# A change to a kernel

A Trainium2 kernel in raw Bass. Each change is traced through the code before it is run; then its result is given, and at the end why.

## The inputs

From the reference program:

~~~python
D_MODEL = 1024
BATCH = 1
SEQ = 512
DEPTH = 2
HEAD_DIM = 64
DIFF_W = (D_MODEL * 3 // 8)
DELTA_W = (D_MODEL * 3 // 8)
CONV_CH = D_MODEL - DIFF_W - DELTA_W
DIFF_HEADS = DIFF_W // HEAD_DIM
DIFF_DIM = HEAD_DIM // 2
DELTA_HEADS = DELTA_W // HEAD_DIM
CONV_WIDTH = 31
SHORT_CONV = 3
CHUNK = 64
Q_BLOCK = 128
D_FF = 4 * D_MODEL
IN_W = 2 * CONV_CH + 3 * DIFF_W + 4 * DELTA_W + 4 * DELTA_HEADS
NORM_EPS = 1e-6
N_EVEN = (DEPTH + 1) // 2
N_ODD = DEPTH // 2
MIX_WIDTH = 1024
A_GROUPS = 4
A_GROUP_DIM = 128
A_WIDTH = A_GROUPS * A_GROUP_DIM
CHUNK_2 = 128
SGU_LN_EPS = 1e-5
B_HEADS = 8
B_HEAD_DIM = 64
B_WIDTH = B_HEADS * B_HEAD_DIM
DECAY_LORA = 64
ICLR_LORA = 64
GATE_LORA = 128
B_IN = 3 * B_WIDTH + DECAY_LORA + ICLR_LORA + GATE_LORA
RWKV_GN_EPS = 64e-5
IN0 = 2 * A_WIDTH + B_IN
C_HEADS = 8
C_KV_HEADS = 2
C_GROUP = C_HEADS // C_KV_HEADS
C_HEAD_DIM = 64
C_WIDTH = C_HEADS * C_HEAD_DIM
KV_WIDTH = C_KV_HEADS * C_HEAD_DIM
N_BRANCH = 3
CMP_LEN = 32
SLC_BLK = 64
def setup_inputs(seed=0):
    out = dict(first_inputs(seed))
    for name, value in second_inputs(seed + 1).items():
        if name != "x":
            out[name + "_2"] = value
    return out
def setup_inputs(seed=0):
    import zlib
    import numpy as np
    out = dict(_drawn_inputs(seed))
    spreads = {}
    factors = {'conv_ln_b': 3.538,
     'sgu_ln_b_2': 8.0,
     'rwkv_w2_2': 6.028,
     'rwkv_gn_b_2': 7.045,
     'nsa_cmp_pos_k_2': 8.0,
     'nsa_cmp_pos_v_2': 5.627,
     'nsa_cmp_k_w1_2': 3.498,
     'nsa_cmp_k_w2_2': 3.495,
     'moe_router_b_2': 4.997}
    for name, (base, spread) in spreads.items():
        noise = np.random.default_rng([zlib.crc32(name.encode()), seed]).standard_normal(out[name].shape)
        drawn = base * np.exp(spread * noise) if base else spread * noise
        out[name] = jnp.asarray(drawn.astype(out[name].dtype))
    for name, factor in factors.items():
        out[name] = (out[name] * factor).astype(out[name].dtype)
    return out
~~~

## The kernel

This version passes the check below. Parts that the changes do not touch are left out, as marked.

~~~python
from contextlib import ExitStack, contextmanager
import math
import numpy as np
import concourse.bass as bass
# ... lines 5 to 10 stand in the diff
P = 128
SEQ = 512
D_MODEL = 1024
KD = D_MODEL // P
TT = SEQ // P
DEPTH = 2
HEAD = 64
# ... lines 18 to 23 left out
DELTA_HEADS = DELTA_W // HEAD
CONV_CH = D_MODEL - DIFF_W - DELTA_W
CONV_T = CONV_CH // P
CONV_WIDTH = 31
SHORT_CONV = 3
D_FF = 4 * D_MODEL
# ... lines 30 to 42 left out
E_U, E_R, E_K, E_V, E_WA, E_G = 0, 4, 8, 12, 16, 17
# ... lines 44 to 46 left out
C_HEADS = 8
# ... lines 48 to 51 left out
CMP_LEN = 32
CMP_STRIDE = 16
N_CMP = (SEQ - CMP_LEN) // CMP_STRIDE + 1
CMP_HIDDEN = 256
ROT_DIM = HEAD // 4
ROPE_THETA = 500000.0
D_WIDTH = 512
TMO = 2 * KV_WIDTH + C_HEADS * N_BRANCH
O_Q, O_KC, O_VC, O_KS, O_KW, O_BG, O_CG, O_HD = 0, 4, 5, 6, 8, 10, 14, 18
UTO = 22
N_EXPERTS = 8
# ... lines 63 to 68 stand in the diff
class Columns:
    def __init__(self):
        self.at, self.size = {}, 0
    def add(self, name, n):
        self.at[name] = (self.size, n)
        self.size += n
        return self
    def __call__(self, tensor, name, i=None, n=1):
        first, size = self.at[name]
        if i is None:
            return tensor[:, first:first + size]
        return tensor[:, first + i:first + i + n]
CONST = Columns()
for _name, _n in [("ident", P), ("ones", P), ("pair_ones", P), ("rot", P),
                  ("lower_in", P), ("upper_in", P), ("upper_strict", P), ("neg_lower_strict", P),
# ... lines 84 to 91 stand in the diff
                  ("subln", 1), ("delta_conv", 3 * PAIRS1 * SHORT_CONV), ("delta_norm", 1)]:
    VEC1.add(_name, _n)
VECE = Columns()
for _name, _n in [("norm_mix", KD), ("norm_ffn", KD), ("mu", 14), ("w0", RW_PAIRS), ("a0", RW_PAIRS),
# ... lines 96 to 98 left out
for _name, _n in [("norm_mix", KD), ("norm_ffn", KD), ("final", KD), ("pos_k", CMP_LEN), ("pos_v", CMP_LEN),
                  ("conv", (D_WIDTH // P) * 3)]:
    VECO.add(_name, _n)
class Steps:
    def __init__(self, engine, sem):
        self.engine, self.sem, self.count, self.open = engine, sem, {}, set()
    def did(self, instruction, sem=None):
        sem = self.sem if sem is None else sem
        self.count[sem] = self.count.get(sem, 0) + 1
        self.open.add(sem)
        return instruction.then_inc(sem, 1)
    def settle(self):
        for sem in [s for s in self.count if s in self.open]:
            self.engine.wait_ge(sem, self.count[sem])
        self.open = set()
@contextmanager
def phase(nc, *names):
    sems = [nc.alloc_semaphore(f"{n}_{nc.next_id()}") for n in names]
    with nc.Block() as block:
        yield (block, *sems)
    nc.clear_and_free_semaphores(sems)
    nc.all_engine_barrier()
@contextmanager
def buffers(nc, **shapes):
    with ExitStack() as stack:
        yield [stack.enter_context(nc.sbuf_tensor(f"{n}_{nc.next_id()}", s, F32)) for n, s in shapes.items()]
def rms_norm(nc, mem, source, gain, out, add_to=None):
    with buffers(nc, squares=[P, KD, SEQ], scale=[P, SEQ]) as (squares, scale), phase(
# ... lines 127 to 130 left out
        def _(act):
            for k in range(KD):
                nc.scalar.activation(squares[:, k, :], source[:, k, :], ACT.Square).then_inc(squares_ready, 1)
            act.wait_ge(sum_ready, 1)
            nc.scalar.activation(scale[:, :], total[:, :], ACT.Sqrt, bias=mem.eps[:, 0:1],
                                 scale=1.0 / D_MODEL).then_inc(root_ready, 1)
        @block.tensor
        def _(pe):
            for k in range(KD):
                pe.wait_ge(squares_ready, k + 1)
                last = nc.tensor.matmul(total[:, :], CONST(mem.const, "ones"), squares[:, k, :],
                                        start=(k == 0), stop=(k == KD - 1))
            last.then_inc(sum_ready, 1)
# ... lines 144 to 158 left out
def linear(nc, mem, weights, units, tiles, kt, source, evacuate, on_vector=False, gated=None):
    size = tiles * kt * P
# ... lines 161 to 164 left out
    with phase(nc, *names) as (block, *sems):
        filled, gate_ready = sems[:SLOTS], sems[SLOTS:2 * SLOTS]
        product, taken = sems[2 * SLOTS:2 * SLOTS + n_banks], sems[2 * SLOTS + n_banks:]
# ... lines 168 to 175 left out
        def _(sp):
            def fill(i, s):
                sp.dma_start(mem.ring[:, s, 0:size], weights(i * SLOTS + s)).then_inc(filled[s], 16)
            for s in range(min(SLOTS, units)):
                fill(0, s)
            def refill(i, slots):
                for s in range(slots):
                    sp.wait_ge(product[(s + 1) * tiles - 1], i)
# ... lines 184 to 190 left out
        def _(pe):
            def multiply(i, slots):
                for s in range(slots):
                    pe.wait_ge(filled[s], i * 16 + 16)
                    for j in range(tiles):
                        b = s * tiles + j
                        pe.wait_ge(bank_free[b], i + 1)
                        for k in range(kt):
                            at = (j * kt + k) * P
                            last = nc.tensor.matmul(mem.bank[b][:, :], mem.ring[:, s, at:at + P], source[:, k, :],
                                                    start=(k == 0), stop=(k == kt - 1))
                        last.then_inc(product[b], 1)
            rounds(pe, multiply)
        if gated is not None:
            @block.scalar
            def _(act):
                for s in range(SLOTS):
                    act.sem_inc(gate_ready[s], 1)
                def activate(i, slots):
                    for s in range(slots):
                        act.wait_ge(product[2 * s], i + 1)
# ... lines 212 to 216 left out
            def _(dve):
                for s in range(SLOTS):
                    dve.sem_inc(taken[2 * s + 1], 1)
                def multiply(i, slots):
                    for s in range(slots):
                        dve.wait_ge(product[2 * s + 1], i + 1)
                        dve.wait_ge(gate_ready[s], i + 2)
                        evacuate(mem.bank[2 * s + 1], i * SLOTS + s, gated[:, s, :]).then_inc(taken[2 * s + 1], 1)
# ... lines 225 to 227 left out
        def _(taker):
            for b in range(n_banks):
                taker.sem_inc(taken[b], 1)
            def take(i, slots):
                for b in range(slots * tiles):
                    taker.wait_ge(product[b], i + 1)
                    evacuate(mem.bank[b], i * n_banks + b).then_inc(taken[b], 1)
            rounds(taker, take)
def tile_at(tensor, index):
    return tensor[:, bass.ds(index, 1), :].rearrange("p a n -> p (a n)")
def copy_out(nc, out):
    def evacuate(bank, tile):
        return nc.scalar.activation(tile_at(out, tile), bank[:, :], ACT.Copy)
    return evacuate
# ... lines 242 to 249 left out
        def _(sp):
            sp.dma_start(w[:, 0:KD * cols], weights).then_inc(filled, 16)
        @block.tensor
        def _(pe):
            pe.wait_ge(filled, 16)
            for t in range(TT):
                for k in range(KD):
                    last = nc.tensor.matmul(mem.bank[t][:, 0:cols], source[:, k, t * P:(t + 1) * P],
                                            w[:, k * cols:(k + 1) * cols], start=(k == 0), stop=(k == KD - 1))
                last.then_inc(product, 1)
        @block.scalar
        def _(act):
            for t in range(TT):
                act.wait_ge(product, t + 1)
                nc.scalar.activation(out[:, t, 0:cols], mem.bank[t][:, 0:cols], ACT.Copy).then_inc(taken, 1)
            act.wait_ge(taken, TT)
def squared_relu_mlp(nc, mem, w_up, w_down):
    with buffers(nc, hidden=[P, D_FF // P, SEQ]) as (hidden,):
# ... lines 268 to 270 left out
        with phase(nc, "squared") as (block, squared):
            half = D_FF // P // 2
            @block.vector
            def _(dve):
                for q in range(half):
                    nc.vector.tensor_tensor(hidden[:, q, :], hidden[:, q, :], hidden[:, q, :], ALU.mult)
            @block.scalar
            def _(act):
                for q in range(half, 2 * half):
                    nc.scalar.activation(hidden[:, q, :], hidden[:, q, :], ACT.Square)
        linear(nc, mem, w_down, KD, 1, D_FF // P, hidden, copy_out(nc, mem.h))
def conv_module(nc, mem, vec, u, y):
    half = CONV_WIDTH // 2
    with buffers(nc, padded=[P, CONV_T, SEQ + 2 * half], acc=[P, CONV_T, SEQ], sig=[P, CONV_T, SEQ],
                 squares=[P, CONV_T, SEQ], scale=[P, SEQ]) as (padded, acc, sig, squares, scale), phase(
            nc, "gate_ready", "conv_done", "mean_ready", "centred", "squares_ready", "var_ready",
            "root_ready", "normed", "dve_steps") as (
            block, gate_ready, conv_done, mean_ready, centred, squares_ready, var_ready,
            root_ready, normed, dve_steps):
        total, spread = mem.bank[0], mem.bank[1]
# ... lines 291 to 308 left out
                last = nc.tensor.matmul(total[:, :], CONST(mem.const, "ones"), acc[:, c, :],
                                        start=(c == 0), stop=(c == CONV_T - 1))
# ... lines 311 to 313 left out
                last = nc.tensor.matmul(spread[:, :], CONST(mem.const, "ones"), squares[:, c, :],
                                        start=(c == 0), stop=(c == CONV_T - 1))
# ... lines 316 to 354 left out
    with buffers(nc, prod=[P, 2, DIFF_DIM], dots=[P, 4]) as (prod, dots), phase(
            nc, "dots_ready", "exps_ready", "dve_steps") as (block, dots_ready, exps_ready, dve_steps):
# ... lines 357 to 372 left out
        def _(act):
            act.wait_ge(dots_ready, 1)
            nc.scalar.activation(dots[:, 2:4], dots[:, 0:2], ACT.Exp).then_inc(exps_ready, 1)
# ... lines 376 to 378 left out
    with buffers(nc, coef=[P, 2], dist=[P, TT, SEQ]) as (coef, dist):
# ... lines 380 to 514 left out
GH = 2 * DELTA_HEADS
def delta_gates(nc, mem, gates, tm, cols, rows):
    with buffers(nc, beta=[P, TT, GH], pre=[P, TT, GH], soft=[P, TT, GH], g=[P, TT, GH], rate=[P, GH],
                 run=[P, TT, GH], total=[P, TT, GH]) as (beta, pre, soft, g, rate, run, total), phase(
            nc, "beta_ready", "pre_ready", "soft_ready", "g_ready", "summed", "taken", "row_ready", "row_taken",
            "shifted", "exped", "act_steps", "dve_steps") as (
            block, beta_ready, pre_ready, soft_ready, g_ready, summed, taken, row_ready, row_taken,
            shifted, exped, act_steps, dve_steps):
# ... lines 523 to 574 left out
                nc.tensor.matmul(whole[:, t * GH:(t + 1) * GH], CONST(mem.const, "ones"), g[:, t, :],
                                 start=True, stop=True)
# ... lines 577 to 589 left out
    with buffers(nc, conv=[P, 3, SEQ], taps=[P, 3 * SHORT_CONV], squares=[P, 2, SEQ], scale=[P, 2, SEQ],
                 kk=[P, 2, SEQ], kq=[P, 2, SEQ], decay=[P, 2, SEQ]) as (
            conv, taps, squares, scale, kk, kq, decay), phase(
            nc, "conv_done", "silued", "squared", "summed", "rooted", "normed", "turned", "turned_taken",
            "product", "product_taken", "bounded", "exped", "dve_steps", "act_steps") as (
            block, conv_done, silued, squared, summed, rooted, normed, turned, turned_taken,
# ... lines 596 to 704 left out
    with buffers(nc, joint=[P, count, SEQ]) as (joint,), phase(
            nc, "start", *[f"{w}{n}" for n in range(count) for w in ("through", "joined", "grown", "added")]) as (
            block, start, *sems):
        through, joined, grown, added = sems[0::4], sems[1::4], sems[2::4], sems[3::4]
# ... lines 709 to 757 left out
    with buffers(nc, w=[P, 2, SEQ], qg=[P, 2, SEQ], last=[P, 2, TT], state=[P, 2, HEAD], fresh=[P, 2, 2, P],
                 o=[P, 2, SEQ], squares=[P, SEQ], scale=[P, SEQ], gate=[P, SEQ]) as (
            w, qg, last_decay, state, fresh, o, squares, scale, gate), phase(
            nc, "scaled", "solved", "solved_taken", "rows_exped", "queries", "passed0", "passed1", "fresh0", "fresh1",
            "out0", "out1", "grown0", "grown1", "state0", "state1", "out_taken0", "out_taken1", "summed_dirs",
            "squared", "summed", "rooted", "gate_ready", "dve_steps") as (
# ... lines 764 to 905 left out
        self.full, self.turned = mem.h[:, 0:4, :], mem.h[:, 4:8, :]
        ring = mem.ring[:, :, :].rearrange("p s n -> p (s n)")
        size = 4 * SEQ
        self.neg = ring[:, 0:size].rearrange("p (n s) -> p n s", n=4)
        self.seen = ring[:, size:2 * size].rearrange("p (n s) -> p n s", n=4)
        rows = [ring[:, 2 * size + i * 2 * SEQ:2 * size + (i + 1) * 2 * SEQ] for i in range(4)]
# ... lines 912 to 914 left out
    with buffers(nc, cols=[P, KINDS, TT, GH], rows=[P, GH, SEQ]) as (cols, rows):
# ... lines 916 to 926 left out
    with buffers(nc, mix=[P, A_GROUPS, P], bias=[P, A_GROUPS, P], ln=[P, 2, A_WIDTH], stats=[P, n_stats, 6],
                 moments=[P, n_stats, 2], root=[P, n_stats], shift=[P, n_stats]) as (
            mix, bias, ln, stats, moments, root, shift), phase(
            nc, "loaded", "gelued", "u_ready", "spread", "rooted", "normed", "mixed", "dve_steps") as (
            block, loaded, gelued, u_ready, spread, rooted, normed, mixed, dve_steps):
        @block.sync
        def _(sp):
            sp.dma_start(mix[:, :, :], a["sgu_w"]).then_inc(loaded, 16)
            sp.dma_start(bias[:, :, :], a["sgu_b"].partition_broadcast(P)).then_inc(loaded, 16)
            sp.dma_start(ln[:, :, :], a["sgu_ln"].partition_broadcast(P)).then_inc(loaded, 16)
        @block.scalar
        def _(act):
            for t in range(TT):
                nc.scalar.activation(pv[:, t, :], pv[:, t, :], ACT.Gelu_apprx_tanh).then_inc(gelued, 1)
            for g in range(A_GROUPS):
                nc.scalar.activation(u[:, E_U + g, :], u[:, E_U + g, :], ACT.Gelu_apprx_tanh).then_inc(u_ready, 1)
            act.wait_ge(spread, 1)
            nc.scalar.activation(root[:, :], moments[:, :, 1], ACT.Sqrt, bias=mem.eps[:, 1:2]).then_inc(rooted, 1)
# ... lines 945 to 987 left out
        def _(pe):
            pe.wait_ge(normed, 1)
            for g in range(A_GROUPS):
                for c in range(TT):
                    last = nc.tensor.matmul(mem.bank[g][:, c * P:(c + 1) * P], pv[:, c, groups[g]], mix[:, g, :],
                                            start=True, stop=True)
                last.then_inc(mixed, 1)
# ... lines 995 to 1013 left out
    with buffers(nc, wa2=[P, B_WIDTH], g2=[P, B_WIDTH]) as (wa2, g2), phase(
            nc, "loaded", "inner", "product", "taken", "dve_steps") as (block, loaded, inner, product, taken,
                                                                        dve_steps):
        @block.sync
        def _(sp):
            sp.dma_start(wa2[:, :], a["wa2"]).then_inc(loaded, 16)
            sp.dma_start(g2[:, :], a["g2"]).then_inc(loaded, 16)
# ... lines 1021 to 1047 left out
        def _(dve):
            dve.wait_ge(taken, 3 * RW_PAIRS)
            nc.vector.tensor_scalar(decay[:, :, :], decay[:, :, :], -math.exp(-0.5), None, ALU.mult)
class TimeMix:
    def __init__(self, mem, v, gate, bonus, factor, par):
        self.v, self.gate, self.bonus, self.factor, self.par = v, gate, bonus, factor, par
        ring = mem.ring[:, :, :].rearrange("p s n -> p (s n)")
# ... lines 1055 to 1058 left out
        pairs = [ring[:, (8 + 2 * i) * SEQ:(10 + 2 * i) * SEQ].rearrange("p (n s) -> p n s", n=2) for i in range(4)]
        self.neg, self.key_past, self.key_seen, self.rate_seen = pairs
        self.full, self.turned = mem.h[:, 0:2, :], mem.h[:, 2:4, :]
# ... lines 1062 to 1311 left out
def gated_tile(nc, hidden):
    def evacuate(bank, tile, silu):
        return nc.vector.tensor_tensor(tile_at(hidden, tile), silu, bank[:, :], ALU.mult)
    return evacuate
# ... lines 1316 to 1382 left out
        def _(pe):
            for i, t in enumerate(tiles):
                nc.tensor.matmul(mem.bank[i][:, :], CONST(mem.const, "rot"), u[:, t, :], start=True, stop=True) \
                    .then_inc(rotated, 1)
# ... lines 1387 to 1406 left out
        def _(sp):
            for c in range(C_KV):
                sp.dma_start(first[lanes[c], :, :], w1).then_inc(loaded, 16)
            sp.dma_start(second[:, :, :], w2).then_inc(loaded, 16)
        @block.vector
        def _(dve):
            by_stride = z.rearrange("p (m r) -> p r m", r=CMP_STRIDE)
            for part in range(CMP_LEN // CMP_STRIDE):
                at = pos[:, part * CMP_STRIDE:(part + 1) * CMP_STRIDE].unsqueeze(2)
                nc.vector.tensor_tensor(blocks[:, part * CMP_STRIDE:(part + 1) * CMP_STRIDE, :],
                                        by_stride[:, :, part:part + N_CMP],
                                        at.broadcast_to([P, CMP_STRIDE, N_CMP]), ALU.add).then_inc(blocks_ready, 1)
# ... lines 1419 to 1455 left out
def sparse_attention(nc, mem, rope, u, tm, k_cmp, v_cmp, y):
# ... lines 1457 to 1461 left out
    with nc.Fori(0, C_KV) as kv, nc.Fori(0, C_GROUP // 2) as half, buffers(
# ... lines 1463 to 1480 left out
        def _(act):
# ... lines 1482 to 1500 left out
            for n, (h, t) in enumerate(units):
# ... lines 1502 to 1505 left out
                for branch in (SLC, WIN):
                    i = 2 * n + branch
                    nc.scalar.activation(probs[:, n % 2, branch, 0:width], score_bank(n, branch)[:, 0:width], ACT.Exp,
                                         bias=tops[:, i:i + 1], accum_out=sums[:, i:i + 1]).then_inc(exped, 1)
# ... lines 1510 to 1572 left out
        def _(dve):
# ... lines 1574 to 1590 left out
            mask = CONST(mem.const, "cmp_min").rearrange("p (t n) -> p t n", t=TT)
# ... lines 1592 to 1637 left out
            def weigh(n):
                h, t = units[n]
                width, i = (t + 1) * P, 2 * n
                dve.wait_ge(exped, 2 * n + 2)
# ... lines 1642 to 1679 left out
def lay_out_odd(i, a):
    w = i["o_w_in_2"][0]
    at = C_HEADS * HEAD
# ... lines 1683 to 1701 left out
    a["router_b"] = i["moe_router_b_2"][0]
    a["w_expert"] = np.stack([weight_units(interleaved(g, u), 2)
                              for g, u in zip(i["moe_w_gate_2"][0], i["moe_w_up_2"][0])])
    a["w_expert_down"] = np.stack([weight_units(w, 1) for w in i["moe_w_down_2"][0]])
# ... lines 1706 to 1718 stand in the diff
            sp.dma_start(bias[:, :], a["router_b"].partition_broadcast(P)).then_inc(loaded, 16)
        @block.tensor
        def _(pe):
            pe.wait_ge(loaded, 32)
            for t in range(TT):
                for k in range(KD):
                    last = nc.tensor.matmul(mem.bank[0][:, t * N_EXPERTS:(t + 1) * N_EXPERTS],
                                            mem.h[:, k, t * P:(t + 1) * P],
# ... lines 1727 to 1798 stand in the diff
            return stack.enter_context(nc.sbuf_tensor(name, shape, F32))
        self.x = sb("x_res", [P, KD, SEQ])
        self.h = sb("h_branch", [P, KD, SEQ])
        self.ring = sb("weight_ring", [P, SLOTS, SLOT])
# ... lines 1803 to 1806 left out
def load(nc, *pairs):
    with phase(nc, "loaded") as (block, loaded):
        @block.sync
        def _(sp):
            for to, source in pairs:
                sp.dma_start(to, source).then_inc(loaded, 16)
            sp.wait_ge(loaded, 16 * len(pairs))
def layer_of(array, l):
    one = array[bass.ds(l, 1)]
    names = "abcdefg"[:len(one.shape) - 1]
    return one.rearrange(f"z {' '.join(names)} -> (z {names[0]}) {' '.join(names[1:])}")
def unit_of(array, l=None):
    def weights(u):
        if l is None:
            return array[bass.ds(u, 1)].rearrange("a p n -> (a p) n")
        return array[bass.ds(l, 1), bass.ds(u, 1)].rearrange("z a p n -> (z a p) n")
    return weights
# ... lines 1824 to 1883 left out
def constants():
    i, j = np.arange(P)[:, None], np.arange(P)[None, :]
    c = np.zeros((P, CONST.size), np.float32)
    def put(name, value):
        CONST(c, name)[...] = value
# ... lines 1889 to 1891 left out
    half, d = ROT_DIM // 2, np.arange(P) % HEAD
# ... lines 1893 to 1907 left out
    put("causal_min", np.where(i >= j, 3e38, -BIG))
    put("neg_slopes", -np.asarray(alibi_slopes(DIFF_HEADS), np.float32))
    t = (np.arange(TT)[None, :, None] * P + np.arange(P)[:, None, None])
    seen = (np.arange(N_CMP) * CMP_STRIDE + CMP_LEN - 1)[None, None, :] <= t
# ... lines 1912 to 1919 stand in the diff
        low = (i // (2 * b) == j // (2 * b)) & (i // b % 2 == 1) & (j // b % 2 == 0)
        levels[:, 0, n, :], levels[:, 1, n, :] = low.T, low
    q = (np.arange(TT)[None, :, None] * P + np.arange(P)[:, None, None])
    dist = np.abs(q - np.arange(SEQ)[None, None, :]).astype(np.float32)
    pos = np.arange(SEQ, dtype=np.float32)
    freq = (np.float32(ROPE_THETA) ** (-np.arange(0, ROT_DIM, 2, dtype=np.float32) / np.float32(ROT_DIM))).astype(np.float32)
    angle = pos[:, None] * freq[None, :]
    rope = np.zeros((P, 2, SEQ), np.float32)
    rope[:, 0, :] = 1
# ... lines 1929 to 1935 stand in the diff
    w_in = i["w_in"]
    o_dv, o_g, o_b = 2 * CONV_CH + 2 * DIFF_W, 2 * CONV_CH + 3 * DIFF_W, 2 * CONV_CH + 3 * DIFF_W + 4 * DELTA_W
    fm = np.concatenate([w_in[:, :, :o_dv], w_in[:, :, o_g:o_b]], axis=2)
# ... lines 1939 to 1946 left out
    for l in range(DEPTH):
        def put(name, value):
            VEC1(vec[l], name)[...] = value
# ... lines 1950 to 1957 left out
        put("subln", np.tile(i["diff_subln_w"][l], 2)[:, None])
        put("delta_conv", i["delta_conv_w"][l].reshape(SHORT_CONV, 3 * PAIRS1, P).transpose(2, 1, 0).reshape(P, -1))
        put("delta_norm", np.tile(i["delta_norm_w"][l], 2)[:, None])
# ... lines 1961 to 1967 left out
def kernel(**inputs):
# ... lines 1969 to 1975 left out
    result = run_bass_kernel_spmd(nc, [{f"in_{n}": v for n, v in arrays.items()}], core_ids=[0])
    y = result.results[0]["out"]
    return np.ascontiguousarray(y.transpose(2, 1, 0).reshape(1, SEQ, D_MODEL))
~~~

## The check

Each version is built for the chip and then run in the instruction-level simulator with its race detector on. The run must end, and the outputs must be finite and agree with the reference within bounds. A version can fail by a data race, a semaphore race, a deadlock, NaN or inf, wrong values, a read of memory that it has not written, or a refusal by the build. The simulator fills memory that was never written with NaN and refuses most reads of bytes that still belong to an earlier tile.

## Change 1, to the kernel above

~~~diff
--- before.py
+++ after.py
@@ -5,6 +5,7 @@
 from concourse import mybir
 F32 = mybir.dt.float32
 U32 = mybir.dt.uint32
+I32 = mybir.dt.int32
 ACT = mybir.ActivationFunctionType
 ALU = mybir.AluOpType
 AX_X = mybir.AxisListType.X
@@ -63,6 +64,11 @@
 TOP_K = 2
 EXPERT_DIM = 1408
 EXP_T = EXPERT_DIM // P
+BLOCK = 192
+BLOCK_TILES = -(-BLOCK // P)
+MAX_JOBS = N_EXPERTS + (SEQ * TOP_K - N_EXPERTS) // BLOCK
+UNPICKED = 2.0 ** 14
+EXP_SLOTS = 4
 LEVELS = int(math.log2(P))
 SLOTS = 2
 SLOT = 4096
@@ -84,8 +90,12 @@
                   ("lower_strict_max", P), ("upper_strict_max", P), ("upper_in_min", P), ("lower_in_min", P),
                   ("causal_min", P), ("neg_slopes", DIFF_HEADS),
                   ("cmp_min", TT * N_CMP), ("cmp_one", TT * N_CMP), ("not_first", SEQ),
-                  ("experts", N_EXPERTS), ("eps", 4)]:
+                  ("eps", 4)]:
     CONST.add(_name, _n)
+CONSTM = Columns()
+for _name, _n in [("experts", N_EXPERTS), ("experts_upto", N_EXPERTS * N_EXPERTS), ("jobs", MAX_JOBS + 1),
+                  ("job_slots", MAX_JOBS + 1), ("slots", BLOCK)]:
+    CONSTM.add(_name, _n)
 VEC1 = Columns()
 for _name, _n in [("pre_mix", KD), ("post_mix", KD), ("pre_mlp", KD), ("post_mlp", KD),
                   ("conv_w", CONV_T * CONV_WIDTH), ("conv_b", CONV_T), ("ln_w", CONV_T), ("ln_b", CONV_T),
@@ -1706,13 +1716,25 @@
 def lay_out_second(i, a):
     lay_out_even(i, a)
     lay_out_odd(i, a)
-def route(nc, mem, a, gate, rows):
+def route(nc, mem, a, tokens, job_key, job_gate, job_expert, job_count):
     with buffers(nc, router=[P, KD * N_EXPERTS], bias=[P, N_EXPERTS], logits=[P, TT, N_EXPERTS],
-                 best=[P, TT, 8], place=[P, TT, 8], part=[P, TT, 2], hot=[P, TT, 2, N_EXPERTS]) as (
-            router, bias, logits, best, place, part, hot), nc.sbuf_tensor(
+                 best=[P, TT, 8], place=[P, TT, 8], part=[P, TT, 2], hot=[P, TT, 2, N_EXPERTS],
+                 gate=[P, TT, N_EXPERTS], mask=[P, TT, N_EXPERTS], key=[P, TT, N_EXPERTS],
+                 blocks=[P, N_EXPERTS], upto=[P, N_EXPERTS], first=[P, N_EXPERTS],
+                 table=[P, N_EXPERTS * N_EXPERTS], member=[P, MAX_JOBS + 1, N_EXPERTS],
+                 ended=[P, MAX_JOBS + 1, N_EXPERTS], wide=[P, TT, MAX_JOBS + 1, N_EXPERTS],
+                 wide_gate=[P, TT, MAX_JOBS + 1, N_EXPERTS], expert=[P, MAX_JOBS + 1]) as (
+            router, bias, logits, best, place, part, hot, gate, mask, key, blocks, upto, first, table, member,
+            ended, wide, wide_gate, expert), nc.sbuf_tensor(
             f"order_{nc.next_id()}", [P, TT, 8], U32) as order, phase(
-            nc, "loaded", "product", "ranked", "exped", "gated", "row", "row_taken", "dve_steps") as (
-            block, loaded, product, ranked, exped, gated, row, row_taken, dve_steps):
+            nc, "loaded", "product", "ranked", "exped", "masked", "turned", "turned_taken", "counted",
+            "dve_steps") as (
+            block, loaded, product, ranked, exped, masked, turned, turned_taken, counted, dve_steps):
+        n_rank = TT * N_EXPERTS
+        rank_of = mem.bank[1][:, 0:n_rank].rearrange("p (t e) -> p t e", t=TT)
+        count_of = mem.bank[1][:, n_rank:n_rank + N_EXPERTS]
+        halves = D_MODEL // SEQ
+        turn_banks = 4
         @block.sync
         def _(sp):
             sp.dma_start(router[:, :], a["router"]).then_inc(loaded, 16)
@@ -1727,72 +1749,291 @@
                                             router[:, k * N_EXPERTS:(k + 1) * N_EXPERTS],
                                             start=(k == 0), stop=(k == KD - 1))
             last.then_inc(product, 1)
-            pe.wait_ge(gated, 1)
-            for e in range(N_EXPERTS):
-                if e >= 2:
-                    pe.wait_ge(row_taken, e - 1)
-                for t in range(TT):
-                    last = nc.tensor.matmul(mem.bank[1 + e % 2][:, t * P:(t + 1) * P],
-                                            gate[:, t, e:e + 1].broadcast_to([P, P]), CONST(mem.const, "ident"),
-                                            start=True, stop=True)
-                last.then_inc(row, 1)
+            for t in range(TT):
+                for half in range(halves):
+                    n = t * halves + half
+                    if n >= turn_banks:
+                        pe.wait_ge(turned_taken, n - turn_banks + 1)
+                    for c in range(SEQ // P):
+                        last = nc.tensor.matmul(mem.bank[2 + n % turn_banks][:, c * P:(c + 1) * P],
+                                                mem.h[:, half * (SEQ // P) + c, t * P:(t + 1) * P],
+                                                CONST(mem.const, "ident"), start=True, stop=True)
+                    last.then_inc(turned, 1)
+            pe.wait_ge(masked, 1)
+            for t in range(TT):
+                for s in range(t + 1):
+                    nc.tensor.matmul(mem.bank[1][:, t * N_EXPERTS:(t + 1) * N_EXPERTS],
+                                     CONST(mem.const, "upper_strict" if s == t else "ones"), mask[:, s, :],
+                                     start=(s == 0), stop=(s == t))
+            for s in range(TT):
+                last = nc.tensor.matmul(count_of, CONST(mem.const, "ones"), mask[:, s, :],
+                                        start=(s == 0), stop=(s == TT - 1))
+            last.then_inc(counted, 1)
         @block.scalar
         def _(act):
+            for n in range(TT * halves):
+                t, half = divmod(n, halves)
+                act.wait_ge(turned, n + 1)
+                nc.scalar.activation(tokens[:, t, half * SEQ:(half + 1) * SEQ], mem.bank[2 + n % turn_banks][:, :],
+                                     ACT.Copy).then_inc(turned_taken, 1)
             act.wait_ge(ranked, 1)
             nc.scalar.activation(part[:, :, 1], part[:, :, 1], ACT.Exp).then_inc(exped, 1)
-            for e in range(N_EXPERTS):
-                act.wait_ge(row, e + 1)
-                nc.scalar.activation(rows[:, e, :], mem.bank[1 + e % 2][:, :], ACT.Copy).then_inc(row_taken, 1)
         @block.vector
         def _(dve):
             steps = Steps(dve, dve_steps)
+            v = nc.vector
             dve.wait_ge(product, 1)
-            steps.did(nc.vector.tensor_tensor(
-                logits[:, :, :], mem.bank[0][:, 0:TT * N_EXPERTS].rearrange("p (t e) -> p t e", t=TT),
+            steps.did(v.tensor_tensor(
+                logits[:, :, :], mem.bank[0][:, 0:n_rank].rearrange("p (t e) -> p t e", t=TT),
                 bias[:, :].unsqueeze(1).broadcast_to([P, TT, N_EXPERTS]), ALU.add))
             steps.settle()
             for t in range(TT):
-                steps.did(nc.vector.max(best[:, t, :], logits[:, t, :]))
+                steps.did(v.max(best[:, t, :], logits[:, t, :]))
             steps.settle()
             for t in range(TT):
-                steps.did(nc.vector.max_index(order[:, t, :], best[:, t, :], logits[:, t, :]))
-            steps.settle()
-            steps.did(nc.vector.tensor_copy(place[:, :, :], order[:, :, :]))
-            steps.did(nc.vector.tensor_tensor(part[:, :, 1], best[:, :, 1], best[:, :, 0], ALU.subtract), ranked)
+                steps.did(v.max_index(order[:, t, :], best[:, t, :], logits[:, t, :]))
+            steps.did(v.tensor_tensor(part[:, :, 1], best[:, :, 1], best[:, :, 0], ALU.subtract), ranked)
+            steps.settle()
+            steps.did(v.tensor_copy(place[:, :, :], order[:, :, :]))
             steps.settle()
             for t in range(TT):
                 for c in range(TOP_K):
-                    steps.did(nc.vector.tensor_scalar(hot[:, t, c, :], CONST(mem.const, "experts"),
-                                                      place[:, t, c:c + 1], None, ALU.is_equal))
+                    steps.did(v.tensor_scalar(hot[:, t, c, :], CONSTM(mem.moe_const, "experts"),
+                                              place[:, t, c:c + 1], None, ALU.is_equal))
+            steps.settle()
+            steps.did(v.tensor_tensor(mask[:, :, :], hot[:, :, 0, :], hot[:, :, 1, :], ALU.add), masked)
             dve.wait_ge(exped, 1)
-            steps.did(nc.vector.tensor_scalar(part[:, :, 0], part[:, :, 1], 1.0, None, ALU.add))
-            steps.settle()
-            steps.did(nc.vector.reciprocal(part[:, :, 0], part[:, :, 0]))
-            steps.settle()
-            steps.did(nc.vector.tensor_tensor(part[:, :, 1], part[:, :, 1], part[:, :, 0], ALU.mult))
+            steps.did(v.tensor_scalar(part[:, :, 0], part[:, :, 1], 1.0, None, ALU.add))
+            steps.settle()
+            steps.did(v.reciprocal(part[:, :, 0], part[:, :, 0]))
+            steps.settle()
+            steps.did(v.tensor_tensor(part[:, :, 1], part[:, :, 1], part[:, :, 0], ALU.mult))
             steps.settle()
             for t in range(TT):
-                steps.did(nc.vector.tensor_scalar(gate[:, t, :], hot[:, t, 0, :], part[:, t, 0:1], None, ALU.mult))
+                steps.did(v.tensor_scalar(gate[:, t, :], hot[:, t, 0, :], part[:, t, 0:1], None, ALU.mult))
             steps.settle()
             for t in range(TT):
-                steps.did(nc.vector.scalar_tensor_tensor(out=gate[:, t, :], in0=hot[:, t, 1, :], scalar=part[:, t, 1:2],
-                                                         in1=gate[:, t, :], op0=ALU.mult, op1=ALU.add),
-                          gated if t == TT - 1 else None)
+                steps.did(v.scalar_tensor_tensor(out=gate[:, t, :], in0=hot[:, t, 1, :], scalar=part[:, t, 1:2],
+                                                 in1=gate[:, t, :], op0=ALU.mult, op1=ALU.add))
+            dve.wait_ge(counted, 1)
+            steps.did(v.tensor_scalar(blocks[:, :], count_of, 0.0, None, ALU.is_gt))
+            for more in range(BLOCK, SEQ, BLOCK):
+                steps.settle()
+                steps.did(v.scalar_tensor_tensor(out=blocks[:, :], in0=count_of, scalar=float(more),
+                                                 in1=blocks[:, :], op0=ALU.is_gt, op1=ALU.add))
+            steps.did(v.scalar_tensor_tensor(out=key[:, :, :], in0=rank_of, scalar=UNPICKED, in1=mask[:, :, :],
+                                             op0=ALU.add, op1=ALU.mult))
+            steps.settle()
+            square = table[:, :].rearrange("p (e f) -> p e f", e=N_EXPERTS)
+            steps.did(v.tensor_tensor(square, blocks[:, :].unsqueeze(1).broadcast_to([P, N_EXPERTS, N_EXPERTS]),
+                                      CONSTM(mem.moe_const, "experts_upto").rearrange("p (e f) -> p e f", e=N_EXPERTS),
+                                      ALU.mult))
+            steps.settle()
+            steps.did(v.tensor_reduce(upto[:, :], square, AX_X, ALU.add))
+            steps.settle()
+            steps.did(v.tensor_tensor(first[:, :], upto[:, :], blocks[:, :], ALU.subtract))
+            steps.did(v.tensor_copy(job_count[:, :], upto[:, N_EXPERTS - 1:N_EXPERTS]))
+            by_job = [P, MAX_JOBS + 1, N_EXPERTS]
+            job = CONSTM(mem.moe_const, "jobs").unsqueeze(2).broadcast_to(by_job)
+            steps.did(v.tensor_tensor(ended[:, :, :], job, upto[:, :].unsqueeze(1).broadcast_to(by_job), ALU.is_ge))
+            steps.settle()
+            steps.did(v.tensor_tensor(member[:, :, :], job, first[:, :].unsqueeze(1).broadcast_to(by_job), ALU.is_ge))
+            steps.did(v.tensor_scalar(upto[:, :], first[:, :], float(BLOCK), -UNPICKED, ALU.mult, ALU.add))
+            steps.settle()
+            steps.did(v.tensor_tensor(member[:, :, :], member[:, :, :], ended[:, :, :], ALU.subtract))
+            steps.did(v.tensor_tensor(key[:, :, :], key[:, :, :],
+                                      upto[:, :].unsqueeze(1).broadcast_to([P, TT, N_EXPERTS]), ALU.add))
+            steps.settle()
+            steps.did(v.tensor_tensor(ended[:, :, :], member[:, :, :],
+                                      CONSTM(mem.moe_const, "experts").unsqueeze(1).broadcast_to(by_job), ALU.mult))
+            for t in range(TT):
+                steps.did(v.tensor_tensor(wide[:, t, :, :], member[:, :, :],
+                                          key[:, t, :].unsqueeze(1).broadcast_to(by_job), ALU.mult))
+                steps.did(v.tensor_tensor(wide_gate[:, t, :, :], member[:, :, :],
+                                          gate[:, t, :].unsqueeze(1).broadcast_to(by_job), ALU.mult))
+            steps.settle()
+            steps.did(v.tensor_reduce(expert[:, :], ended[:, :, :], AX_X, ALU.add))
+            steps.did(v.tensor_reduce(job_key[:, :, :], wide[:, :, :, :], AX_X, ALU.add))
+            steps.did(v.tensor_reduce(job_gate[:, :, :], wide_gate[:, :, :, :], AX_X, ALU.add))
+            steps.settle()
+            steps.did(v.tensor_copy(job_expert[:, :], expert[:, :]))
+            steps.did(v.tensor_tensor(job_key[:, :, :], job_key[:, :, :], CONSTM(mem.moe_const, "job_slots").unsqueeze(1)
+                                      .broadcast_to([P, TT, MAX_JOBS + 1]), ALU.subtract))
             steps.settle()
 def mixture(nc, mem, a):
-    with buffers(nc, gate=[P, TT, N_EXPERTS], rows=[P, N_EXPERTS, SEQ]) as (gate, rows):
-        route(nc, mem, a, gate, rows)
-        with nc.Fori(0, N_EXPERTS) as e, buffers(nc, hidden=[P, EXP_T, SEQ], gated=[P, SLOTS, SEQ],
-                                                 out=[P, KD, SEQ]) as (hidden, gated, out):
-            linear(nc, mem, unit_of(a["w_expert"], e), EXP_T, 2, KD, mem.h, gated_tile(nc, hidden), gated=gated)
-            linear(nc, mem, unit_of(a["w_expert_down"], e), KD, 1, EXP_T, hidden, copy_out(nc, out))
-            with phase(nc, "weighted", "dve_steps") as (block, weighted, dve_steps):
-                @block.vector
-                def _(dve):
-                    row = rows[:, bass.ds(e, 1), :].broadcast_to([P, KD, SEQ])
-                    nc.vector.tensor_tensor(out[:, :, :], out[:, :, :], row, ALU.mult).then_inc(weighted, 1)
-                    dve.wait_ge(weighted, 1)
-                    nc.vector.tensor_tensor(mem.x[:, :, :], mem.x[:, :, :], out[:, :, :], ALU.add)
+    j1 = MAX_JOBS + 1
+    with buffers(nc, tokens=[P, TT, D_MODEL], job_key=[P, TT, j1], job_gate=[P, TT, j1],
+                 moe_const=[P, CONSTM.size]) as (tokens, job_key, job_gate, mem.moe_const), \
+            nc.sbuf_tensor(f"job_expert_{nc.next_id()}", [P, j1], I32) as job_expert, \
+            nc.sbuf_tensor(f"job_count_{nc.next_id()}", [P, 1], I32) as job_count:
+        load(nc, (mem.moe_const[:, :], a["moe_const"]))
+        route(nc, mem, a, tokens, job_key, job_gate, job_expert, job_count)
+        run_jobs(nc, mem, a, tokens, job_key, job_gate, job_expert, job_count)
+def run_jobs(nc, mem, a, tokens, job_key, job_gate, job_expert, job_count):
+    pairs, turns = KD // 2, 3 * BLOCK_TILES
+    heights = [min(P, BLOCK - s * P) for s in range(BLOCK_TILES)]
+    names = [f"glu_filled{s}" for s in range(EXP_SLOTS)] + [f"down_filled{s}" for s in range(EXP_SLOTS)]
+    names += ["picks_ready", "weights_ready", "picked", "picked_out", "glu_product", "silu_ready", "hidden_ready",
+              "down_product", "down_out", "turned", "turned_out", "spread", "added"]
+    with buffers(nc, down_ring=[P, EXP_SLOTS, EXP_T * P], picks=[P, TT, BLOCK], weights=[P, TT, BLOCK],
+                 chosen=[P, KD, BLOCK], silu=[P, EXP_SLOTS, BLOCK], hidden=[P, EXP_T, BLOCK],
+                 result=[P, KD, BLOCK], result_rows=[P, BLOCK_TILES, D_MODEL],
+                 spreader=[P, BLOCK_TILES, SEQ]) as (
+            down_ring, picks, weights, chosen, silu, hidden, result, result_rows, spreader), \
+            phase(nc, *names) as (block, *sems):
+        glu_filled, down_filled = sems[:EXP_SLOTS], sems[EXP_SLOTS:2 * EXP_SLOTS]
+        (picks_ready, weights_ready, picked, picked_out, glu_product, silu_ready, hidden_ready, down_product,
+         down_out, turned, turned_out, spread, added) = sems[2 * EXP_SLOTS:]
+        glu_size = 2 * KD * P
+        glu_ring = mem.ring[:, :, :].rearrange("p s (h n) -> p (s h) n", n=glu_size)
+        glu_uses = [len(range(s, EXP_T, EXP_SLOTS)) for s in range(EXP_SLOTS)]
+        down_uses = KD // EXP_SLOTS
+        low, high = mem.bank[:EXP_SLOTS], mem.bank[EXP_SLOTS:]
+        def two(bank):
+            return bank[:, 0:2 * BLOCK].rearrange("p (a n) -> p a n", a=2)
+        def job_loop(engine, body):
+            jobs = engine.value_load(job_count[0:1, 0:1], min_val=1, max_val=MAX_JOBS)
+            with engine.Fori(0, jobs) as j:
+                body(j)
+        @block.sync
+        def _(sp):
+            def job(j):
+                e = sp.value_load(job_expert[0:1, bass.ds(j, 1)], min_val=0, max_val=N_EXPERTS - 1)
+                for u in range(EXP_T):
+                    s = u % EXP_SLOTS
+                    before = u - EXP_SLOTS if u >= EXP_SLOTS else s + (glu_uses[s] - 1) * EXP_SLOTS - EXP_T
+                    sp.wait_ge(glu_product, j * EXP_T + (EXP_T + before + 1))
+                    sp.dma_start(glu_ring[:, s, :], unit_of(a["w_expert"], e)(u)).then_inc(glu_filled[s], 16)
+                for m in range(KD):
+                    s = m % EXP_SLOTS
+                    sp.wait_ge(down_product, j * KD + (KD + m - EXP_SLOTS + 1))
+                    sp.dma_start(down_ring[:, s, :], unit_of(a["w_expert_down"], e)(m)).then_inc(down_filled[s], 16)
+            job_loop(sp, job)
+        @block.tensor
+        def _(pe):
+            pe.sem_inc(glu_product, EXP_T)
+            pe.sem_inc(down_product, KD)
+            pe.sem_inc(turned, turns)
+            def pick():
+                for p in range(pairs):
+                    for k in (2 * p, 2 * p + 1):
+                        for t in range(TT):
+                            last = nc.tensor.matmul(two(low[p])[:, k % 2, :], tokens[:, t, k * P:(k + 1) * P],
+                                                    picks[:, t, :], start=(t == 0), stop=(t == TT - 1))
+                    last.then_inc(picked, 1)
+            pe.wait_ge(picks_ready, 1)
+            pick()
+            def job(j):
+                pe.wait_ge(picked_out, j * pairs + pairs)
+                for u in range(EXP_T):
+                    s = u % EXP_SLOTS
+                    if u < EXP_SLOTS:
+                        pe.wait_ge(added, j * KD + (KD - EXP_SLOTS + u + 1))
+                    else:
+                        pe.wait_ge(hidden_ready, j * EXP_T + (u - EXP_SLOTS + 1))
+                    pe.wait_ge(glu_filled[s], j * (16 * glu_uses[s]) + 16 * (u // EXP_SLOTS + 1))
+                    for half in range(2):
+                        for k in range(KD):
+                            at = (half * KD + k) * P
+                            last = nc.tensor.matmul(two(low[s])[:, half, :], glu_ring[:, s, at:at + P],
+                                                    chosen[:, k, :], start=(k == 0), stop=(k == KD - 1))
+                    last.then_inc(glu_product, 1)
+                for m in range(KD):
+                    s = m % EXP_SLOTS
+                    if m % 2 == 0:
+                        pe.wait_ge(turned_out, j * turns + (BLOCK_TILES + m // 2 + 1))
+                    pe.wait_ge(down_filled[s], j * (16 * down_uses) + 16 * (m // EXP_SLOTS + 1))
+                    for k in range(EXP_T):
+                        if m == 0:
+                            pe.wait_ge(hidden_ready, j * EXP_T + (k + 1))
+                        last = nc.tensor.matmul(two(high[m // 2])[:, m % 2, :], down_ring[:, s, k * P:(k + 1) * P],
+                                                hidden[:, k, :], start=(k == 0), stop=(k == EXP_T - 1))
+                    last.then_inc(down_product, 1)
+                pe.wait_ge(picks_ready, j + 2)
+                pick()
+                pe.wait_ge(weights_ready, j + 1)
+                pe.wait_ge(picked_out, j * pairs + (pairs + BLOCK_TILES))
+                for s in range(BLOCK_TILES):
+                    for t in range(TT):
+                        last = nc.tensor.matmul(low[s][0:heights[s], t * P:(t + 1) * P],
+                                                weights[:, t, s * P:s * P + heights[s]], CONST(mem.const, "ident"),
+                                                start=True, stop=True)
+                    last.then_inc(turned, 1)
+                for half in range(2):
+                    pe.wait_ge(down_out, j * pairs + (half + 1) * pairs // 2)
+                    for s in range(BLOCK_TILES):
+                        for c in range(KD // 2):
+                            last = nc.tensor.matmul(high[half * BLOCK_TILES + s][0:heights[s], c * P:(c + 1) * P],
+                                                    result[:, half * KD // 2 + c, s * P:s * P + heights[s]],
+                                                    CONST(mem.const, "ident"), start=True, stop=True)
+                        last.then_inc(turned, 1)
+                pe.wait_ge(picked_out, j * pairs + 2 * pairs)
+                for k in range(KD):
+                    if k % (KD // 2) == 0:
+                        pe.wait_ge(turned_out, j * turns + (turns + BLOCK_TILES * (2 + k // (KD // 2))))
+                    if k >= EXP_SLOTS:
+                        pe.wait_ge(added, j * KD + (KD + k - EXP_SLOTS + 1))
+                    for s in range(BLOCK_TILES):
+                        last = nc.tensor.matmul(low[k % EXP_SLOTS][:, :],
+                                                result_rows[0:heights[s], s, k * P:(k + 1) * P],
+                                                spreader[0:heights[s], s, :], start=(s == 0), stop=(s == BLOCK_TILES - 1))
+                    last.then_inc(spread, 1)
+            job_loop(pe, job)
+        @block.scalar
+        def _(act):
+            def take_picked(done):
+                for p in range(pairs):
+                    act.wait_ge(picked, done + (p + 1))
+                    nc.scalar.activation(chosen[:, 2 * p:2 * p + 2, :], two(low[p]), ACT.Copy).then_inc(picked_out, 1)
+            take_picked(0)
+            def job(j):
+                for u in range(EXP_T):
+                    s = u % EXP_SLOTS
+                    act.wait_ge(glu_product, j * EXP_T + (EXP_T + u + 1))
+                    nc.scalar.activation(silu[:, s, :], two(low[s])[:, 0, :], ACT.Silu).then_inc(silu_ready, 1)
+                for p in range(pairs):
+                    act.wait_ge(down_product, j * KD + (KD + 2 * p + 2))
+                    nc.scalar.activation(result[:, 2 * p:2 * p + 2, :], two(high[p]), ACT.Copy).then_inc(down_out, 1)
+                take_picked(j * pairs + pairs)
+            job_loop(act, job)
+        @block.vector
+        def _(dve):
+            dve.sem_inc(turned_out, turns)
+            dve.sem_inc(added, KD)
+            one = CONSTM(mem.moe_const, "slots")
+            def choose(j):
+                for t in range(TT):
+                    last = nc.vector.tensor_scalar(picks[:, t, :], one, job_key[:, t, bass.ds(j, 1)], None, ALU.is_equal)
+                last.then_inc(picks_ready, 1)
+            choose(0)
+            def job(j):
+                for u in range(EXP_T):
+                    s = u % EXP_SLOTS
+                    dve.wait_ge(silu_ready, j * EXP_T + (u + 1))
+                    nc.vector.tensor_tensor(hidden[:, u, :], silu[:, s, :], two(low[s])[:, 1, :], ALU.mult) \
+                        .then_inc(hidden_ready, 1)
+                dve.wait_ge(turned, j * turns + BLOCK_TILES)
+                for t in range(TT):
+                    last = nc.vector.tensor_scalar(weights[:, t, :], one, job_key[:, t, bass.ds(j, 1)],
+                                                   job_gate[:, t, bass.ds(j, 1)], ALU.is_equal, ALU.mult)
+                last.then_inc(weights_ready, 1)
+                dve.wait_ge(picked, j * pairs + pairs)
+                choose(j + 1)
+                for s in range(BLOCK_TILES):
+                    dve.wait_ge(turned, j * turns + (turns + s + 1))
+                    nc.vector.tensor_copy(spreader[0:heights[s], s, :], low[s][0:heights[s], :]).then_inc(turned_out, 1)
+                for half in range(2):
+                    for s in range(BLOCK_TILES):
+                        n = half * BLOCK_TILES + s
+                        dve.wait_ge(turned, j * turns + (turns + BLOCK_TILES + n + 1))
+                        nc.vector.tensor_copy(result_rows[0:heights[s], s, half * SEQ:(half + 1) * SEQ],
+                                              high[n][0:heights[s], :]).then_inc(turned_out, 1)
+                for k in range(KD):
+                    dve.wait_ge(spread, j * KD + (k + 1))
+                    dve.wait_ge(added, j * KD + (k + 1))
+                    nc.vector.tensor_tensor(mem.x[:, k, :], mem.x[:, k, :], low[k % EXP_SLOTS][:, :], ALU.add) \
+                        .then_inc(added, 1)
+            job_loop(dve, job)
 class Memory:
     def __init__(self, nc, stack):
         def sb(name, shape):
@@ -1912,8 +2153,13 @@
     put("cmp_min", np.where(seen, 3e38, -BIG).reshape(P, -1))
     put("cmp_one", seen.reshape(P, -1))
     put("not_first", np.arange(SEQ)[None, :] % P != 0)
-    put("experts", np.arange(N_EXPERTS)[None, :])
     put("eps", np.array([NORM_EPS, 1e-5, RWKV_GN_EPS, 0.0]))
+    m = np.zeros((P, CONSTM.size), np.float32)
+    CONSTM(m, "experts")[...] = np.arange(N_EXPERTS)
+    CONSTM(m, "experts_upto")[...] = np.tril(np.ones((N_EXPERTS, N_EXPERTS))).reshape(-1)
+    CONSTM(m, "jobs")[...] = np.arange(MAX_JOBS + 1)
+    CONSTM(m, "job_slots")[...] = BLOCK * np.arange(MAX_JOBS + 1)
+    CONSTM(m, "slots")[...] = np.arange(BLOCK)
     levels = np.zeros((P, 2, LEVELS, P), np.float32)
     for n in range(LEVELS):
         b = 2 ** n
@@ -1929,7 +2175,7 @@
     for p in range(P):
         if d[p] < ROT_DIM:
             rope[p, 0], rope[p, 1] = np.cos(angle[:, d[p] % half]), np.sin(angle[:, d[p] % half])
-    return {"const": c, "levels": levels, "dist": dist, "rope": rope}
+    return {"const": c, "moe_const": m, "levels": levels, "dist": dist, "rope": rope}
 def lay_out(i):
     a = dict(constants())
     a["x"] = np.ascontiguousarray(i["x"][0].T.reshape(KD, P, SEQ).transpose(1, 0, 2))
~~~

### Trace

1. The hunks in order, without judgement.
 - Header: `I32` is added.
 - Constants: `BLOCK = 192`, `BLOCK_TILES = 2`, `MAX_JOBS = 8 + (1024 - 8)//192 = 13`, `UNPICKED = 16384`, `EXP_SLOTS = 4`.
 - `CONST` loses "experts". `CONSTM` gains five groups: 8 + 64 + 14 + 14 + 192 columns.
 - `route`: token-major `tokens` through banks 2 to 5, ranks and counts in bank 1, job tables `job_key`, `job_gate`, `job_expert`, `job_count`. The semaphores `masked`, `turned`, `turned_taken`, `counted` replace `gated`, `row`, `row_taken`.
 - `mixture`: loads `moe_const`, routes, then calls `run_jobs`.
 - `run_jobs`: one phase with 21 semaphores, eight banks split into `low` and `high`, and a runtime-count loop per engine.
 - `constants`: fills and returns `moe_const`.

2. Route, token turn. `n` runs 0..7 over banks `2 + n % 4`. At n=4 the PE waits `turned_taken >= 1`, which is bank 2's copy; at n=7 it waits for 4. The scalar engine waits `turned >= n + 1`. With lhsT `mem.h[:, half*4+c, t*P:...]` and the identity, the output is token by feature, as `tokens[:, t, half*SEQ:...]` needs. PE order is logits, turns, ranks; ACT order is 8 copies, then Exp. DVE reaches `masked` without waiting on `exped`. No cycle.

3. Does bank 1 lose an accumulation? Groups for t=0..3 and then `count_of` run one after another. Each later `start` clears bits of the bank, but the Trainium skill's PSUM page says data stays, and every earlier group is finished. DVE reads only after `counted`. Bank 0 is not rewritten.

4. Route arithmetic. For a picked token the key is `rank + 16384`, and adding `first*192 - 16384` gives `rank + 192*first`. Subtracting `192*b` leaves 0..191 exactly in its block. An unpicked token is at most about 12*192 - 16384, so negative. `more` takes 192 and 384, giving 1 to 3 blocks for counts to 512. The tril table gives an inclusive prefix, and `member` is `(job >= first) - (job >= upto)`. Jobs past the count have zero membership, key `-192*b`, and match no slot. Sums stay small integers, exact in fp32.

5. Are DVE hazards in the route settled? `max_index` now shares a settle with the subtract; both only read `best`. `place` is copied after that settle. `upto` is overwritten after the settle that follows `job_count` and `ended`. `ended` is rewritten after the settle that follows the subtraction. `gate` writes are covered by the settle inside the `more` loop, before `wide_gate`. `masked` and `ranked` enter `Steps.open` too. Closed. `count_of` and `rank_of` are the only PSUM inputs of their instructions.

6. Space: the `run_jobs` buffers are 22528 + 3072 + 3072 + 6144 + 3072 + 8448 + 6144 + 8192 + 4096 = 64768 bytes. With tokens 16 KiB and x, h, ring 64 KiB this is about 143 KiB plus constants. Some permanent buffers are left out, but the printed ones leave wide room below 208 KiB.

7. Weight rings. `glu_ring` views [P,2,4096] as [P,4,2048]; a unit is 2*8*128 = 2048. `glu_uses` is 3,3,3,2. For u=0, `before = 0 + 8 - 11 = -3`, so job 1 waits `11 + 9 = 20`: unit 8 of job 0, the last use of slot 0. For u=3, `before = -4`: unit 7, right. u=4 waits for 12 in job 0: unit 0. PE waits for `j*48 + 16*(u//4+1)` or `j*32 + ...` on slot 3. Can two fills be in flight on one semaphore? No, since the refill follows a product, which follows the full fill. Down: m=4 waits 9, m=0 of job 1 waits 13 = 8 + 5, unit 4. Right.

8. Low banks. Initial `pick()` fills 0..3; `picked_out >= 4` precedes job 0. In job j, u<4 waits `added >= 8j + 5 + u`, which is the add of k=4+u in job j-1 (initial 8). u=4 waits `hidden_ready >= 11j + 1`; u=10 waits 11j+7. DVE multiplies only after `silu_ready`, so ACT and DVE never read a bank together. The `silu` slot is reused after `hidden_ready`, through `glu_product`. At m=0, k=10 the PE has seen all 11 hidden tiles, so the second `pick()` may overwrite low banks.

9. High banks. m even waits `turned_out >= 6j + 3 + m//2`; copy n of job j-1 brings 6 + 6(j-1) + 2 + n + 1, the same number. `two(high[p])` is copied by ACT after both m. Turns wait `down_out` 4j+2, then 4j+4 (`(half + 1) * pairs // 2`), so `high[0..1]` and then `high[2..3]` are free, and `result` tiles 0..3, then 4..7, are ready.

10. Is there a cycle among engines in the tail of a job? PE needs `picks_ready >= j+2`; DVE gives it after `picked >= 4j+4`, already met, and after `turned >= 6j+2`, met by initial 6 or job j-1's weight turns. PE needs `picked_out >= 4j+6`; ACT gives it after its result copies, whose `down_product` is earlier on PE. DVE spreader copies need `turned` 6j+7 and 6j+8, given before PE waits `down_out`. Closed.

11. Spread. k=0 waits `turned_out >= 6j+10`: two spreader and two half-0 copies. k=4 waits 6j+12. k=4 also waits `added >= 8j+9`. `picked_out >= 4j+8` frees low 2 and 3. DVE waits `added >= 8j+k+1`, the previous job's write of `x[:, k]`, so its same-engine read is ordered. K=128 then K=64 rows of `result_rows` and `spreader`, each fully written on `0:heights[s]`.

12. Buffer reuse in the other direction: `weights` in job j follows `turned >= 6j+2`, job j-1's turns done; `picks` follows `picked`; `chosen` is rewritten after `picked`, which follows the glu reads because matmuls complete in order; `spreader` and `result_rows` follow `turned` increments issued after job j-1's spread matmuls. Single increments on the last of four DVE writes rest on DVE's strict FIFO.

13. Bounds and operands. `choose(j + 1)` reaches index 13 of 14. `job_key[:, t, bass.ds(j, 1)]` is an fp32 [P,1] pointer scalar at a runtime offset, paired with an fp32 `job_gate`; the Trainium skill does not say that a runtime offset is barred. `job_count` and `job_expert` are converted to int32 before the phase barrier. `moe_const` is loaded before the route; the passing of arrays into `a` stands in lines left out. The list size of `mem.bank` is also left out; eight banks exist.

14. Weighing. No count disagrees over first, middle and last trips. The riskiest new access is the PE rewriting `low[u]` at the start of a job against the DVE adds, closed by `pe.wait_ge(added, j * KD + (KD - EXP_SLOTS + u + 1))`. What remains is builder acceptance of the runtime-indexed scalar operands and loop bounds. The forecast is a pass.

Verdict before the run: it passes the check (chance of passing: 80 in 100).

### Result

The version passed the check.

## Why change 1 passed

A near version was refused by the build:

~~~text
AssertionError: ran out of SBUF while allocating tensor decay_1518 (dt.float32[128, 2, 512]); need 4096B, have 3168B (base=226176, top=229344)
  line 2077, in first_block: delta_net(nc, mem, vec, gates, u, tm, y)
  line 928, in delta_net: delta_prepare(nc, mem, vec, u, cols, rows, hp, b)
  line 597, in delta_prepare: with buffers(nc, conv=[P, 3, SEQ], taps=[P, 3 * SHORT_CONV], squares=[P, 2, SEQ], scale=[P, 2, SEQ],
  line 131, in buffers: yield [stack.enter_context(nc.sbuf_tensor(f"{n}_{nc.next_id()}", s, F32)) for n, s in shapes.items()]
~~~

From that version to this one (the hunks that bear on the fault; 8 others are left out):

~~~diff
--- before.py
+++ after.py
@@ -91,7 +91,10 @@
                   ("causal_min", P), ("neg_slopes", DIFF_HEADS),
                   ("cmp_min", TT * N_CMP), ("cmp_one", TT * N_CMP), ("not_first", SEQ),
-                  ("experts", N_EXPERTS), ("experts_upto", N_EXPERTS * N_EXPERTS), ("jobs", MAX_JOBS + 1),
-                  ("job_slots", MAX_JOBS + 1), ("slots", BLOCK), ("eps", 4)]:
+                  ("eps", 4)]:
     CONST.add(_name, _n)
+CONSTM = Columns()
+for _name, _n in [("experts", N_EXPERTS), ("experts_upto", N_EXPERTS * N_EXPERTS), ("jobs", MAX_JOBS + 1),
+                  ("job_slots", MAX_JOBS + 1), ("slots", BLOCK)]:
+    CONSTM.add(_name, _n)
 VEC1 = Columns()
 for _name, _n in [("pre_mix", KD), ("post_mix", KD), ("pre_mlp", KD), ("post_mlp", KD),
@@ -1855,13 +1858,14 @@
             steps.settle()
             steps.did(v.tensor_copy(job_expert[:, :], expert[:, :]))
-            steps.did(v.tensor_tensor(job_key[:, :, :], job_key[:, :, :], CONST(mem.const, "job_slots").unsqueeze(1)
+            steps.did(v.tensor_tensor(job_key[:, :, :], job_key[:, :, :], CONSTM(mem.moe_const, "job_slots").unsqueeze(1)
                                       .broadcast_to([P, TT, MAX_JOBS + 1]), ALU.subtract))
             steps.settle()
 def mixture(nc, mem, a):
     j1 = MAX_JOBS + 1
-    with buffers(nc, tokens=[P, TT, D_MODEL], job_key=[P, TT, j1], job_gate=[P, TT, j1]) as (
-            tokens, job_key, job_gate), \
+    with buffers(nc, tokens=[P, TT, D_MODEL], job_key=[P, TT, j1], job_gate=[P, TT, j1],
+                 moe_const=[P, CONSTM.size]) as (tokens, job_key, job_gate, mem.moe_const), \
             nc.sbuf_tensor(f"job_expert_{nc.next_id()}", [P, j1], I32) as job_expert, \
             nc.sbuf_tensor(f"job_count_{nc.next_id()}", [P, 1], I32) as job_count:
+        load(nc, (mem.moe_const[:, :], a["moe_const"]))
         route(nc, mem, a, tokens, job_key, job_gate, job_expert, job_count)
         run_jobs(nc, mem, a, tokens, job_key, job_gate, job_expert, job_count)
~~~

The rule comes from the near version's message: `decay` in `delta_prepare` needs 4096 B and 3168 B are free (229344 - 226176), so it is 928 B short. `CONST` sits in SBUF as `mem.const` while the first block runs, so every column added to it costs 4 B per partition there, far from the mixture that uses it.

The near version kept "experts", "experts_upto", "jobs", "job_slots" and "slots" in `CONST`: 8 + 64 + 14 + 14 + 192 = 292 columns, or 1168 B. The passing version moves them to `CONSTM`, held as `moe_const=[P, CONSTM.size]` inside `mixture` only and filled by `load(nc, (mem.moe_const[:, :], a["moe_const"]))` before `route`. By this arithmetic, free space at `decay` becomes about 3168 + 1168 = 4336 B, which leaves about 240 B if nothing else changes. `decay` is the last buffer of that list.

In the mixture itself the space is ample: the `run_jobs` buffers take 64768 B, beside 16 KiB of `tokens` and 64 KiB of `x`, `h` and ring.

The semaphore counts of `run_jobs` agree over job boundaries. For example, `added` is waited at 8j + 5 + u, which is the add of tile 4 + u in job j-1. The pass fits this, though it settles nothing about a chip.

The trace in hindsight. The forecast was right. Steps 7 to 12 decided it: their ring, bank and semaphore counts recount correctly. 

Step 6 measured only the mixture and found room there. The tight place is `delta_prepare`, where by the arithmetic above about 240 B remain. The choice to keep the new columns out of `CONST`, visible in step 1, was never weighed for space.

Steps 6 and 13 rested on left-out lines for permanent buffers, the length of `mem.bank` and the passing of arrays. The result settles builder acceptance of runtime-indexed scalar operands and a loaded loop bound, which step 14 left open.

To carry over. When a change adds constants to a tensor that stays in SBUF through the whole kernel, add their bytes at the fullest phase elsewhere, not only in the phase that reads them.
